# A change to a kernel

A Trainium2 kernel in raw Bass. Each change is traced through the code before it is run; then its result is given, and at the end why.

## The inputs

From the reference program:

~~~python
D_MODEL = 2048
BATCH = 1
SEQ = 1024
DEPTH = 1
DEC_BATCH = 8
DEC_SEQ = 16
PAST_LEN = 256
CHUNK = 64
EPS = 1e-6
HEADS_A = 8
KV_HEADS_A = 2
GROUP_A = HEADS_A // KV_HEADS_A
HEAD_DIM_A = 128
IDX_HEADS = 16
IDX_DIM = 64
TOPK_MAX = 256
Q_BLOCK = 128
HEADS_B = 8
DK_B = 128
DV_B = 128
CONV_W = 4
WIDTH_A = HEADS_A * HEAD_DIM_A
KV_WIDTH_A = KV_HEADS_A * HEAD_DIM_A
WIDTH_B = HEADS_B * DV_B
QKV_B = HEADS_B * (2 * DK_B + DV_B)
D_MIX = WIDTH_A + WIDTH_B
PROJ_SIZES = (WIDTH_A, KV_WIDTH_A, KV_WIDTH_A, WIDTH_A, IDX_HEADS * IDX_DIM, IDX_DIM, IDX_HEADS,
              QKV_B, WIDTH_B, HEADS_B, HEADS_B)
PROJ_TOTAL = sum(PROJ_SIZES)
IDX_SCALE = (IDX_HEADS * IDX_DIM) ** -0.5
kernel_name = 'dsa_gated_deltanet_parallel_stream'
_drawn_inputs = setup_inputs
def setup_inputs(seed: int = 0) -> dict:
    key = jax.random.key(seed)
    ks = jax.random.split(key, 16)
    f32 = jnp.float32
    x_prompt = jax.random.normal(ks[0], (BATCH, SEQ, D_MODEL), f32)
    x_sample = jax.random.normal(ks[1], (DEC_BATCH, DEC_SEQ, D_MODEL), f32)
    cache_k = jax.random.normal(ks[2], (DEPTH, DEC_BATCH, PAST_LEN, KV_HEADS_A, HEAD_DIM_A), f32)
    cache_v = jax.random.normal(ks[3], (DEPTH, DEC_BATCH, PAST_LEN, KV_HEADS_A, HEAD_DIM_A), f32)
    cache_idx_k = jax.random.normal(ks[4], (DEPTH, DEC_BATCH, PAST_LEN, IDX_DIM), f32)
    state_conv = jax.random.normal(ks[5], (DEPTH, DEC_BATCH, CONV_W - 1, QKV_B), f32)
    state_delta = 0.1 * jax.random.normal(ks[6], (DEPTH, DEC_BATCH, HEADS_B, DK_B, DV_B), f32)
    norm_w = 1.0 + 0.01 * jax.random.normal(ks[7], (DEPTH, D_MODEL), f32)
    w_in = jax.random.normal(ks[8], (DEPTH, D_MODEL, PROJ_TOTAL), f32) * (D_MODEL ** -0.5)
    conv_w = jax.random.normal(ks[9], (DEPTH, CONV_W, QKV_B), f32) * (CONV_W ** -0.5)
    a_log = jnp.log(jax.random.uniform(ks[10], (DEPTH, HEADS_B), f32, 1.0, 16.0))
    dt = jnp.exp(jax.random.uniform(ks[11], (DEPTH, HEADS_B), f32, jnp.log(1e-3), jnp.log(1e-1)))
    dt_bias = dt + jnp.log(-jnp.expm1(-dt))
    gnorm_w = 1.0 + 0.01 * jax.random.normal(ks[12], (DEPTH, DV_B), f32)
    w_out = jax.random.normal(ks[13], (DEPTH, D_MIX, D_MODEL), f32) * (D_MIX ** -0.5)
    final_norm_w = 1.0 + 0.01 * jax.random.normal(ks[14], (D_MODEL,), f32)
    return {'x_prompt': x_prompt, 'x_sample': x_sample, 'cache_k': cache_k, 'cache_v': cache_v,
            'cache_idx_k': cache_idx_k, 'state_conv': state_conv, 'state_delta': state_delta,
            'norm_w': norm_w, 'w_in': w_in, 'conv_w': conv_w, 'a_log': a_log, 'dt_bias': dt_bias,
            'gnorm_w': gnorm_w, 'w_out': w_out, 'final_norm_w': final_norm_w}
def setup_inputs(seed=0):
    import zlib
    import numpy as np
    out = dict(_drawn_inputs(seed))
    spreads = {}
    factors = {'norm_w': 3.025, 'gnorm_w': 8.0, 'final_norm_w': 5.557}
    for name, (base, spread) in spreads.items():
        noise = np.random.default_rng([zlib.crc32(name.encode()), seed]).standard_normal(out[name].shape)
        drawn = base * np.exp(spread * noise) if base else spread * noise
        out[name] = __import__('jax').numpy.asarray(drawn.astype(out[name].dtype))
    for name, factor in factors.items():
        out[name] = (out[name] * factor).astype(out[name].dtype)
    return out
~~~

## The kernel

This version passes the check below. Parts that the changes do not touch are left out, as marked.

~~~python
from contextlib import ExitStack
import concourse.bass as bass
from concourse import mybir
F32 = mybir.dt.float32
F32R = mybir.dt.float32r
BF16 = mybir.dt.bfloat16
ACT = mybir.ActivationFunctionType
ALU = mybir.AluOpType
AX_X = mybir.AxisListType.X
P = 128
D = 2048
KT = D // P
SEQ = 1024
DEC_B, DEC_T, PAST = 8, 16, 256
NT = SEQ // P
TILES = NT + 1
TOK = TILES * P
CHUNK = 64
EPS = 1e-6
H = 8
KV = 2
GROUP = H // KV
HD = 128
IH, ID = 16, 64
# ... lines 25 to 28 left out
C_Q, C_K, C_V, C_Z = 0, 1024, 1280, 1536
C_QI, C_KI, C_WI, C_B, C_ZB, C_AB = 2560, 3584, 3648, 3664, 6736, 7760
# ... lines 31 to 38 left out
NCH = 4
CK = KT // NCH
# ... lines 41 to 44 left out
def normalise_inputs(nc, io, hH, hL, ident):
    with ExitStack() as ctx:
# ... lines 47 to 52 left out
        SLOTS = 3
# ... lines 54 to 57 left out
        stat = sbt("stat", [P, SLOTS, 4])
        hf = [sbt(f"hf{i}", [P, 4, P]) for i in range(2)]
        turned = [ctx.enter_context(nc.psum_tensor(f"turned{i}", [P, 4, P], F32)) for i in range(4)]
        pw = ctx.enter_context(nc.psum_tensor("pw", [P, KT], F32))
        ident_ready, normw_loaded, normw_turned, normw_ready = map(
            sem, ["ident_ready", "normw_loaded", "normw_turned", "normw_ready"])
        x_loaded = [sem(f"x_loaded{i}") for i in range(SLOTS)]
        x_free, squared, meaned, rooted, scaled = map(sem, ["x_free", "squared", "meaned", "rooted", "scaled"])
        quad_turned, weighted, high_ready, low_ready = map(
            sem, ["quad_turned", "weighted", "high_ready", "low_ready"])
        xp = io["x_prompt"].rearrange("b (t p) d -> (b t) p d", p=P)
        xs = io["x_sample"].rearrange("b t d -> (b t) d")
        with nc.Block() as block:
# ... lines 71 to 78 left out
            def _(pool):
# ... lines 80 to 83 left out
                for q in range(4 * TILES):
                    t, j = divmod(q, 4)
                    pool.wait_ge(high_ready, q + 1)
                    cols = slice(t * P, (t + 1) * P)
                    pool.tensor_tensor(hL[:, 4 * j:4 * j + 4, cols], hf[q % 2][:, :, :],
                                       hH[:, 4 * j:4 * j + 4, cols].bitcast(F32), ALU.subtract).then_inc(low_ready, 1)
            @block.scalar
            def _(act):
                for t in range(TILES):
# ... lines 93 to 96 left out
                    nc.scalar.activation(squares[:, :], x[s][:, :], ACT.Square,
                                         accum_out=stat[:, s, 0:1]).then_inc(squared, 1)
                    act.wait_ge(meaned, 2 * (t + 1))
                    nc.scalar.activation(stat[:, s, 3:4], stat[:, s, 2:3], ACT.Sqrt).then_inc(rooted, 1)
                    act.wait_ge(rooted, t + 1)
                    nc.scalar.activation(x[s][:, :], x[s][:, :], ACT.Copy, scale=stat[:, s, 3:4]).then_inc(scaled, 1)
            @block.tensor
            def _(pe):
# ... lines 105 to 107 left out
                for q in range(4 * TILES):
                    t, j = divmod(q, 4)
                    pe.wait_ge(scaled, t + 1)
                    if q >= 4:
                        pe.wait_ge(weighted, q - 3)
# ... lines 113 to 117 left out
            def _(dve):
# ... lines 119 to 121 left out
                def statistics(t):
                    s = t % SLOTS
                    dve.wait_ge(squared, t + 1)
                    nc.vector.tensor_scalar(stat[:, s, 1:2], stat[:, s, 0:1], 1.0 / D, EPS, ALU.mult, ALU.add).then_inc(meaned, 1)
                    dve.wait_ge(meaned, 2 * t + 1)
                    nc.vector.reciprocal(stat[:, s, 2:3], stat[:, s, 1:2]).then_inc(meaned, 1)
                statistics(0)
                for q in range(4 * TILES):
# ... lines 130 to 133 left out
                    if q >= 2:
                        dve.wait_ge(low_ready, q - 1)
                    nc.vector.tensor_tensor(hf[q % 2][:, :, :], turned[q % 4][:, :, :],
                                            normw[:, 4 * j:4 * j + 4].unsqueeze(2).to_broadcast([P, 4, P]),
                                            ALU.mult).then_inc(weighted, 1)
                    dve.wait_ge(weighted, q + 1)
                    nc.vector.tensor_copy(hH[:, 4 * j:4 * j + 4, t * P:(t + 1) * P], hf[q % 2][:, :, :]).then_inc(high_ready, 1)
                dve.wait_ge(low_ready, 4 * TILES)
        return used
def project_and_select(nc, io, scratch, hH, hL, ident, done_with):
    with ExitStack() as ctx:
# ... lines 145 to 151 left out
        raw = [sbt(f"raw{c}", [P, CK, P]) for c in range(NCH)]
        wH = [sbt(f"wH{i}", [P, CK, P], F32R) for i in range(2)]
        wL = [sbt(f"wL{i}", [P, CK, P], F32R) for i in range(2)]
# ... lines 155 to 177 left out
        high_ready = sem("high_ready")
        low_ready = sem("low_ready")
        products = sem("products")
        evacuated, pt_stored = map(sem, ["evacuated", "pt_stored"])
        idx_loaded, q_loaded, tables = map(sem, ["idx_loaded", "q_loaded", "tables"])
        turned, turned_out, new_k_stored = map(sem, ["turned", "turned_out", "new_k_stored"])
        rel_done, relu_done, acc_done, picked, summed = map(
            sem, ["rel_done", "relu_done", "acc_done", "picked", "summed"])
        dve_step, mask_ready, mask_stored, kiw_loaded = map(sem, ["dve_step", "mask_ready", "mask_stored", "kiw_loaded"])
# ... lines 187 to 200 left out
        with nc.Block() as block:
            @block.sync
            def _(sp):
                def load_block(s, cols):
                    for c in range(NCH):
                        sp.wait_ge(low_ready, s * NCH + c + 1)
                        width = LAST_COLS if cols is None else P
                        src = (w_view[:, c * CK:(c + 1) * CK, FULL_BLOCKS * P:PROJ] if cols is None
                               else w_view[:, c * CK:(c + 1) * CK, bass.ds(cols, P)])
# ... lines 210 to 250 left out
            def _(pool):
                for old in done_with:
                    pool.sem_clear(old)
                pool.sem_inc(low_ready, CREDIT * NCH)
# ... lines 255 to 264 left out
                def low_parts(s):
                    for c in range(NCH):
                        pool.wait_ge(high_ready, s * NCH + c + 1)
                        pool.tensor_tensor(wL[c % 2][:, :, :], raw[c][:, :, :], wH[c % 2][:, :, :].bitcast(F32),
                                           ALU.subtract).then_inc(low_ready, 1)
# ... lines 270 to 274 left out
            def _(act):
                act.sem_inc(pt_stored, 16 * CREDIT)
                act.sem_inc(evacuated, 3 * CREDIT)
                def high_part(s, c):
                    act.wait_ge(w_loaded[c], s * 16 + 16)
                    act.wait_ge(products, s * STEPS + (3, 6, 7, 8)[c])
                    nc.scalar.activation(wH[c % 2][:, :, :], raw[c][:, :, :], ACT.Copy).then_inc(high_ready, 1)
                def block_steps(s, rows, cols, more=True):
# ... lines 283 to 287 left out
                    for g in range(3):
                        act.wait_ge(products, s * STEPS + 4 + g + STEPS * CREDIT)
                        nc.scalar.activation(ptbuf[0:rows, g * G3:(g + 1) * G3], bank[g][0:rows, 0:G3], ACT.Copy).then_inc(evacuated, 1)
                    act.wait_ge(evacuated, s * 3 + 3 + 3 * CREDIT)
                    act.dma_start(proj[cols, :], ptbuf[0:rows, :]).then_inc(pt_stored, 16)
# ... lines 293 to 304 left out
                for i, ((lo, hi), b0) in enumerate(zip(segs, base)):
                    if i == 1:
                        for half in range(2):
                            act.wait_ge(turned, half + 1)
                            n0, n1 = (0, 5) if half == 0 else (5, 9)
                            nc.scalar.activation(kiN[:, n0:n1, :], bank[3 + half][:, 0:(n1 - n0) * 80].rearrange("p (t c) -> p t c", c=80), ACT.Copy).then_inc(turned_out, 1)
                        for n in range(4):
                            act.wait_ge(turned, 3 + n)
                            nc.scalar.activation(kcT[:, 2 * n:2 * n + 2, 0:PAST], bank[(5, 6, 3, 4)[n]][0:ID, 0:512].rearrange("d (b s) -> d b s", b=2), ACT.Copy).then_inc(turned_out, 1)
                        act.wait_ge(turned, 7)
                        nc.scalar.activation(wbc[:, :, :], bank[7][:, 0:256].rearrange("p (a t) -> p a t", a=2), ACT.Copy, scale=IDX_SCALE).then_inc(turned_out, 1)
# ... lines 316 to 321 left out
                block_steps(FULL_BLOCKS, LAST_COLS, slice(FULL_BLOCKS * P, PROJ), more=False)
            @block.tensor
            def _(pe):
                pe.sem_inc(products, STEPS * CREDIT)
                def block_products(s, cols):
                    for c in range(NCH):
                        pe.wait_ge(low_ready, s * NCH + c + 1 + NCH * CREDIT)
                        for g in range(3):
                            if c == 0:
                                pe.wait_ge(evacuated, s * 3 + g + 1)
                            for k in range(CK):
                                kk = c * CK + k
                                tok = slice(g * G3, (g + 1) * G3)
                                first, end = c == 0 and k == 0, c == NCH - 1 and k == CK - 1
# ... lines 336 to 377 left out
                def prompt_index(i, t):
                    pe.wait_ge(idx_loaded, 16 * (5 + DEC_B))
                    pe.wait_ge(q_loaded, 16 * i)
                    for u, (hd, c) in enumerate(RELS[t], rel_base[t]):
                        pe.wait_ge(relu_done, u - BANKS_REL + 1)
                        width = min(512, (t + 1) * P - c)
                        rows = slice(hd % 2 * ID, hd % 2 * ID + ID)
                        pe.matmul(rel[u % BANKS_REL][:, 0:width], qi[i % 2][rows, hd // 2, :], kiT[rows, c:c + width],
# ... lines 386 to 445 left out
        self.sem, self.per = sem, per
# ... lines 447 to 454 left out
def prepare_heads(nc, io, scratch, keep, ident, done_with):
    with ExitStack() as ctx:
# ... lines 457 to 471 left out
        loaded, tabled, built, stepped, acted, turned, moved, stored = map(
            sem, ["loaded", "tabled", "built", "stepped", "acted", "turned", "moved", "stored"])
        gate_loaded, kv_loaded, summed, drained = map(sem, ["gate_loaded", "kv_loaded", "summed", "drained"])
# ... lines 475 to 479 left out
        with nc.Block() as block:
            @block.sync
            def _(sp):
# ... lines 483 to 496 left out
                for name, c in (("new_k", 0), ("new_v", 2 * P)):
                    sp.dma_start(io[name + "_prompt"].rearrange("a b (t p) k d -> p (a b t) (k d)", p=P), flat[:, 0:NT, c:c + 2 * P]).then_inc(stored, 16)
                    sp.dma_start(io[name + "_sample"].rearrange("a b t k d -> (a b t) (k d)"), flat[:, NT, c:c + 2 * P]).then_inc(stored, 16)
                sp.wait_ge(stored, 64)
                sp.wait_ge(loaded, 16 * 8)
            @block.gpsimd
            def _(pool):
# ... lines 504 to 522 left out
                chain(pool.tensor_scalar(K["dmT"][:, :, :], K["cum"][:, :, :], 1.0, -OUT_MASK, ALU.subtract, ALU.mult))
                chain(pool.tensor_scalar(K["dmN"][:, :, :], K["dmN"][:, :, :], 1.0, -OUT_MASK, ALU.subtract, ALU.mult))
# ... lines 525 to 538 left out
            def _(pe):
# ... lines 540 to 550 left out
                pe.wait_ge(stepped, 9)
# ... lines 552 to 557 left out
            def _(act):
                act.wait_ge(stepped, 3)
# ... lines 560 to 564 left out
                for t in range(TILES):
                    act.wait_ge(turned, t + 2)
                    nc.scalar.activation(kvN[:, t, :, :], bank[t % 4][:, :, :], ACT.Copy).then_inc(moved, 1)
                act.wait_ge(stepped, 11)
# ... lines 569 to 571 left out
                for t in range(NT):
                    last = nc.scalar.activation(K["vN"][:, t, :, :], kvN[:, t, 2:4, :], ACT.Copy)
                    last.then_inc(drained, 1)
            @block.vector
            def _(dve):
                n = [0]
                def chain(instruction):
                    n[0] += 1
                    instruction.then_inc(stepped, 1)
                    dve.wait_ge(stepped, n[0])
# ... lines 582 to 596 left out
                chain(nc.vector.tensor_tensor(wk[1][:, :, :], gcp[:, 1, :, :], wk[0][:, :, :], ALU.subtract))
# ... lines 598 to 656 left out
def run_heads(nc, io, scratch, keep, ident):
    with ExitStack() as ctx:
# ... lines 659 to 662 left out
        proj, mix = scratch["proj"], scratch["mix"]
# ... lines 664 to 709 left out
        gates_cur, squares, norms, rooted, scaled, kv_scaled = (signal(n, k) for n, k in (
            ("gates_cur", 1), ("squares", 1), ("norms", 5), ("rooted", 1), ("scaled", 1), ("kv_scaled", 3)))
# ... lines 712 to 749 left out
        with nc.Block() as block:
            @block.sync
            def _(sp):
                for sig in (mixa_stored, mixb_stored, state_stored, sm_stored, tail_stored, rows_loaded, x_loaded, qz_loaded, zb_loaded, s_loaded):
                    sp.sem_inc(sig.sem, sig.per)
                def load_x(h):
# ... lines 756 to 760 left out
                    for n in range(3):
                        rows = proj[bass.ds(h * P + (C_B + n * H * P), P), :]
                        sp.dma_start(xin[:, n, 3:], rows[:, 0:SEQ]).then_inc(x_loaded.sem, 16)
                        sp.dma_start(xsm[:, n, :, 3:], rows[:, SEQ:TOK].rearrange("p (b t) -> p b t", b=DEC_B)).then_inc(x_loaded.sem, 16)
# ... lines 765 to 779 left out
                def store(h):
                    wait(sp, sm_state, h, DEC_B)
                    sp.dma_start(io["new_delta_sample"].rearrange("a b h k v -> k (a h) b v")[:, bass.ds(h, 1), :, :].rearrange("k h b v -> k (h b) v"), Ss[:, :, :]).then_inc(sm_stored.sem, 16)
                    wait(sp, mixa_ready, h, NT)
                    sp.dma_start(mix[bass.ds(h * P, P), 0:SEQ], mixA[:, :]).then_inc(mixa_stored.sem, 16)
                def store_end(h):
# ... lines 786 to 788 left out
                    sp.dma_start(mix[bass.ds(h * P + H * P, P), :], mixB[:, :]).then_inc(mixb_stored.sem, 16)
# ... lines 790 to 793 left out
                with sp.Fori(0, H - 1) as h:
# ... lines 795 to 798 left out
                    store(h)
# ... lines 800 to 803 left out
                store(H - 1)
# ... lines 805 to 848 left out
            def _(act):
                for sig in (rows_ready, taps, silued, tails_ready, tails_out, nat_ready, squares, rooted, qk_ready, decay_ready, last_ready, wt_ready, uw_ready,
# ... lines 851 to 854 left out
                copy = lambda out, in_, **kw: nc.scalar.activation(out, in_, ACT.Copy, **kw)
                def rows(h, _k):
# ... lines 857 to 887 left out
                def root(h, _k):
                    wait(act, norms, h, 3)
                    do(ssq[:, 1, :, :], ssq[:, 2, :, :], ACT.Sqrt).then_inc(rooted.sem, 1)
# ... lines 891 to 929 left out
                def out_root(h, _k):
                    wait(act, o_norms, h, 3)
                    do(ssq[:, 2, :, 0], ssq[:, 1, :, 0], ACT.Sqrt).then_inc(o_rooted.sem, 1)
# ... lines 933 to 943 left out
                over_heads(act, {
                    "N_rows": rows, "N_tails": tails, "N_tap": tap, "N_silu": silu, "N_turn": natural,
                    "D_squares": head_squares, "D_norms": root, "D_turn": qk_out, "D_decay": decay, "D_level": level,
# ... lines 947 to 950 left out
            def _(pe):
# ... lines 952 to 954 left out
                def rows(h, _k):
# ... lines 956 to 1087 left out
                def sample_state(h, _k):
                    wait(pe, s_loaded, h, 16)
                    wait(pe, uw_ready, h, TILES)
                    for b in range(DEC_B):
                        tok = slice(b * DEC_T, (b + 1) * DEC_T)
# ... lines 1093 to 1128 left out
                def steps(kv):
                    return {
                        "N_rows": rows, "N_tails": tails, "N_turn": natural, "A_logits": logits_of(kv), "A_turn_p": turn_p,
# ... lines 1132 to 1141 left out
            def _(dve):
# ... lines 1143 to 1146 left out
                def conv(h, i):
# ... lines 1148 to 1153 left out
                    ys = y[:, n, SEQ:].rearrange("p (b t) -> p b t", b=DEC_B)
                    V.scalar_tensor_tensor(out=ys, in0=xsm[:, n, :, j:j + DEC_T], scalar=w, in1=ys, op0=ALU.mult, op1=ALU.add).then_inc(convolved.sem, 1)
                def rows(h, _k):
# ... lines 1157 to 1197 left out
                def unit(h, _k):
                    wait(dve, rooted, h, 1)
# ... lines 1200 to 1203 left out
                def decay(h, t):
# ... lines 1205 to 1212 left out
                    V.scalar_tensor_tensor(out=dd[t % 2][:, 0, :], in0=cum, scalar=gc, in1=K["dmT"][:, s, :], op0=ALU.subtract, op1=ALU.add).then_inc(diff_ready.sem, 1)
                    V.scalar_tensor_tensor(out=dd[t % 2][:, 1, :], in0=cum, scalar=gc, in1=K["dmN"][:, s, :], op0=ALU.subtract, op1=ALU.subtract, reverse1=True).then_inc(diff_ready.sem, 1)
# ... lines 1215 to 1221 left out
                def first(h, g):
# ... lines 1223 to 1225 left out
                    V.tensor_tensor(TU[:, lo:hi, 0, :], eye, Bm[0][:, lo:hi, :], ALU.subtract).then_inc(tu_first.sem, 1)
                    wait(dve, b0_turned, h, g + 1)
                    V.tensor_tensor(TU[:, lo:hi, 1, :], eye, quad(2 + g % 2)[:, 0:hi - lo, :], ALU.subtract).then_inc(tu_first.sem, 1)
                def level(h, s):
# ... lines 1230 to 1241 left out
                    V.tensor_tensor(TU[:, lo:hi, n0:, :], TU[:, lo:hi, n0:, :], z[:, :, n0:, :], ALU.subtract).then_inc(tu_ready.sem, 1)
                def sample_new(h, _k):
                    wait(dve, sm_back, h, 1)
                    V.tensor_tensor(vn[:, :], uw[:, NT, 0, :], big[:, 3, 0:P], ALU.subtract).then_inc(sm_vn.sem, 1)
# ... lines 1246 to 1257 left out
                def state(h, t):
# ... lines 1259 to 1263 left out
                    V.tensor_tensor(vn[:, :], uw[:, t, 0, :], big[:, 0, 0:P], ALU.subtract).then_inc(vn_ready.sem, 1)
# ... lines 1265 to 1288 left out
                over_heads(dve, {
                    "N_rows": rows, "N_conv": conv, "A_bias": bias, "A_values": values, "A_turn_o": turn_o,
# ... lines 1291 to 1300 left out
def attend_samples(nc, io, scratch, keep, ident):
    with ExitStack() as ctx:
# ... lines 1303 to 1306 left out
        proj, mix = scratch["proj"], scratch["mix"]
# ... lines 1308 to 1330 left out
        cache_loaded, q_loaded, z_loaded, v_loaded, tabled, stepped, silued = map(
            sem, ["cache_loaded", "qs_loaded", "zs_loaded", "v_loaded", "s_tabled", "s_stepped", "s_silued"])
        turned, moved, lg_done, lg_ready, bias_ready, exp_ready = map(
            sem, ["s_turned", "s_moved", "s_lg_done", "s_lg_ready", "s_bias_ready", "s_exp_ready"])
        p_turned, p_ready, pv_done, inv_ready, on_ready, on_turned, mixed, stored = map(
            sem, ["s_p_turned", "s_p_ready", "s_pv_done", "s_inv_ready", "s_on_ready", "s_on_turned", "s_mixed", "s_stored"])
        with nc.Block() as block:
            @block.sync
            def _(sp):
                sp.dma_start(kn[:, :, :, :], io["cache_k"].rearrange("a b (n p) k d -> p (a b) n (k d)", p=P)).then_inc(cache_loaded, 16)
                for k in range(KV):
                    for b in range(DEC_B):
                        at = SEQ + b * DEC_T
                        rows = slice(C_Q + k * GROUP * P, C_Q + (k + 1) * GROUP * P)
                        sp.dma_start(qs[:, k, b, :, :], proj[rows, at:at + DEC_T].rearrange("(g d) t -> d g t", d=P)).then_inc(q_loaded, 16)
# ... lines 1346 to 1351 left out
                sp.dma_start(mix[0:H * P, SEQ:].rearrange("(h d) t -> d h t", d=P), mixS[:, :, :]).then_inc(stored, 16)
                sp.wait_ge(stored, 16)
# ... lines 1354 to 1425 left out
            def _(act):
                for i in range(UNITS):
                    k, pair = divmod(i, PAIRS)
                    act.wait_ge(turned, i + 1)
                    nc.scalar.activation(kT[:, k, 2 * pair:2 * pair + 2, 0:PAST], bank[i % 4][:, :].rearrange("d (b s) -> d b s", b=2), ACT.Copy).then_inc(moved, 1)
                act.wait_ge(z_loaded, 16)
                nc.scalar.activation(zs[:, :, :], zs[:, :, :], ACT.Silu).then_inc(silued, 1)
                for i in range(UNITS):
                    act.wait_ge(bias_ready, i + 1)
                    nc.scalar.activation(lg[i % 2][:, :], lg[i % 2][:, :], ACT.Exp, scale=SCALE, bias=am[:, i, 1:2], accum_out=am[:, i, 2:3]).then_inc(exp_ready, 1)
                    act.wait_ge(p_turned, i + 1)
                    if i >= 2:
                        act.wait_ge(pv_done, i - 1)
                    nc.scalar.activation(pT[i % 2][:, 0:2, :], bank[2 + i % 2][:, 0:2 * P].rearrange("p (n c) -> p n c", n=2), ACT.Copy)
                    nc.scalar.activation(pT[i % 2][0:DEC_T, 2, :], bank[2 + i % 2][0:DEC_T, 2 * P:3 * P], ACT.Copy).then_inc(p_ready, 1)
            @block.vector
            def _(dve):
                n = [0]
                def chain(instruction):
                    n[0] += 1
                    instruction.then_inc(stepped, 1)
                    dve.wait_ge(stepped, n[0])
                V = nc.vector
                dve.wait_ge(tabled, 4 + 2 * DEC_B)
                chain(V.tensor_tensor(bval[:, 2, :], bval[:, 0, :], keep["segcol"][:, :], ALU.mult))
                chain(V.tensor_reduce(col[:, 0:1], bval[:, 2, :], AX_X, ALU.add))
                chain(V.tensor_tensor(bval[:, 2, :], bval[:, 1, :], keep["segcol"][:, :], ALU.mult))
                chain(V.tensor_reduce(col[:, 2:3], bval[:, 2, :], AX_X, ALU.add))
                chain(V.tensor_copy(col[:, 3:4], pcol[:, :]))
                chain(V.tensor_tensor(col[:, 1:2], col[:, 3:4], col[:, 0:1], ALU.subtract))
                chain(V.tensor_copy(rowf[:, :], row[:, :]))
                chain(V.tensor_scalar(rowf[:, :], rowf[:, :], col[:, 1:2], None, ALU.add))
                chain(V.scalar_tensor_tensor(out=rowf[:, :], in0=rowf[:, :], scalar=-1.0, in1=rowf[:, :], op0=ALU.mult, op1=ALU.min))
                for k in range(KV):
                    chain(V.tensor_scalar(alibi[:, k, :], rowf[:, :], col[:, 2:3], 2.0 ** (-8.0 * k * GROUP / H), ALU.mult, ALU.mult))
                def add(i):
                    dve.wait_ge(lg_done, i + 1)
                    if i >= 2:
                        dve.wait_ge(p_turned, i - 1)
                    V.tensor_tensor(lg[i % 2][:, :], bank[i % 2][:, 0:LS], alibi[:, i // PAIRS, :], ALU.add).then_inc(lg_ready, 1)
                    dve.wait_ge(lg_ready, i + 1)
                    chain(V.tensor_reduce(am[:, i, 0:1], lg[i % 2][:, :], AX_X, ALU.max))
                    V.tensor_scalar(am[:, i, 1:2], am[:, i, 0:1], -SCALE, None, ALU.mult).then_inc(bias_ready, 1)
                def gate(i):
                    k, pair = divmod(i, PAIRS)
                    dve.wait_ge(on_turned, i + 1)
                    out = mixS[:, k * GROUP:(k + 1) * GROUP, 2 * DEC_T * pair:2 * DEC_T * (pair + 1)].rearrange("d g (b t) -> d b g t", b=2)
                    z = zs[:, k * GROUP:(k + 1) * GROUP, 2 * DEC_T * pair:2 * DEC_T * (pair + 1)].rearrange("d g (b t) -> d b g t", b=2)
                    V.tensor_tensor(out, bank[6 + i % 2][:, 0:P].rearrange("d (b g t) -> d b g t", b=2, g=GROUP), z, ALU.mult).then_inc(mixed, 1)
                add(0)
                dve.wait_ge(silued, 1)
                for i in range(UNITS):
                    if i + 1 < UNITS:
                        add(i + 1)
                    if i:
                        gate(i - 1)
                    dve.wait_ge(exp_ready, i + 1)
                    V.reciprocal(am[:, i, 3:4], am[:, i, 2:3]).then_inc(inv_ready, 1)
                    dve.wait_ge(inv_ready, i + 1)
                    dve.wait_ge(pv_done, i + 1)
                    V.tensor_scalar(oN[i % 2][:, :], bank[4 + i % 2][:, 0:P], am[:, i, 3:4], None, ALU.mult).then_inc(on_ready, 1)
                gate(UNITS - 1)
THIRD_TILES = 3
NW = 512
def project_out(nc, io, scratch):
    with ExitStack() as ctx:
        def sbt(name, shape, dt=F32):
            return ctx.enter_context(nc.sbuf_tensor(name, shape, dt))
        def sem(name):
            return ctx.enter_context(nc.semaphore(name))
        mix = scratch["mix"]
        THIRDS = TILES // THIRD_TILES
        CB = D // NW
        QUARTERS = KT // CK
        CH = 4
        TT = THIRD_TILES * P
        raw = [sbt(f"oraw{i}", [P, CK, NW]) for i in range(2)]
        wH = [sbt(f"owH{i}", [P, CK, NW], F32R) for i in range(2)]
        wL = [sbt(f"owL{i}", [P, CK, NW], F32R) for i in range(2)]
        mraw = [sbt(f"mraw{i}", [P, KT // 4, TT]) for i in range(2)]
        mH = sbt("mH", [P, KT, TT], F32R)
        mL = sbt("mL", [P, KT, TT], F32R)
        x = [sbt(f"ox{i}", [P, THIRD_TILES, NW]) for i in range(2)]
        yv = sbt("yv", [P, THIRD_TILES, D])
        fw = sbt("fw", [P, D])
        squares = sbt("osquares", [P, D])
        stat = sbt("ostat", [P, THIRD_TILES, 4])
        bank = [ctx.enter_context(nc.psum_tensor(f"ob{i}", [P, NW], F32)) for i in range(2 * THIRD_TILES)]
        w_loaded = [sem(f"ow_loaded{i}") for i in range(2)]
# ... lines 1515 to 1521 stand in the diff
        xp = io["x_prompt"].rearrange("b (t p) d -> p (b t) d", p=P)
        xs = io["x_sample"].rearrange("b t d -> (b t) d")
# ... lines 1524 to 1546 stand in the diff
                    cols = slice(c * NW, (c + 1) * NW)
                    if r < THIRDS - 1:
                        sp.dma_start(x[i % 2][:, :, :], xp[:, r * THIRD_TILES:(r + 1) * THIRD_TILES, cols]).then_inc(x_loaded[i % 2], 16)
                    else:
                        sp.dma_start(x[i % 2][:, 0:THIRD_TILES - 1, :], xp[:, r * THIRD_TILES:NT, cols]).then_inc(x_loaded[i % 2], 16)
                        sp.dma_start(x[i % 2][:, THIRD_TILES - 1, :], xs[:, cols]).then_inc(x_loaded[i % 2], 16)
            @block.gpsimd
# ... lines 1554 to 1565 stand in the diff
                        n += 1
# ... lines 1567 to 1610 stand in the diff
                            if ch == 0 and i >= 2:
                                pe.wait_ge(added, THIRD_TILES * (i - 2) + t + 1)
                            for k in range(CK):
                                kk = ch * CK + k
                                a = slice(t * P, (t + 1) * P)
                                first, end = kk == 0, kk == KT - 1
                                pe.matmul(o, mL[:, kk, a], wH[n % 2][:, k, :], start=first, stop=False)
                                pe.matmul(o, mH[:, kk, a], wL[n % 2][:, k, :], start=False, stop=False)
                                last = pe.matmul(o, mH[:, kk, a], wH[n % 2][:, k, :], start=False, stop=end)
                        last.then_inc(chunk_used, 1)
                        n += 1
            @block.vector
# ... lines 1623 to 1629 stand in the diff
                    for t in range(THIRD_TILES):
# ... lines 1631 to 1636 stand in the diff
                            V.tensor_tensor_reduce(out=squares[:, :], in0=yv[:, t, :], in1=yv[:, t, :], scale=1.0, scalar=0.0, op0=ALU.mult, op1=ALU.add, accum_out=stat[:, t, 0:1]).then_inc(squared, 1)
                            dve.wait_ge(squared, k + 1)
                            V.tensor_scalar(stat[:, t, 1:2], stat[:, t, 0:1], 1.0 / D, EPS, ALU.mult, ALU.add).then_inc(stepped, 1)
                            dve.wait_ge(stepped, 2 * k + 1)
                            V.reciprocal(stat[:, t, 2:3], stat[:, t, 1:2]).then_inc(stepped, 1)
                        for t in range(THIRD_TILES):
                            k = r * THIRD_TILES + t
                            dve.wait_ge(rooted, k + 1)
                            V.scalar_tensor_tensor(out=yv[:, t, :], in0=yv[:, t, :], scalar=stat[:, t, 3:4], in1=fw[:, :], op0=ALU.mult, op1=ALU.mult).then_inc(weighted, 1)
INPUTS = ["x_prompt", "x_sample", "cache_k", "cache_v", "cache_idx_k", "state_conv", "state_delta", "norm_w", "w_in",
          "conv_w", "a_log", "dt_bias", "gnorm_w", "w_out", "final_norm_w"]
OUTPUTS = [("y_prompt", (1, SEQ, D)), ("y_sample", (DEC_B, DEC_T, D)),
           ("new_k_prompt", (1, 1, SEQ, KV, HD)), ("new_v_prompt", (1, 1, SEQ, KV, HD)), ("new_idx_k_prompt", (1, 1, SEQ, ID)),
           ("new_conv_prompt", (1, 1, 3, 3 * H * HD)), ("new_delta_prompt", (1, 1, H, HD, HD)),
           ("new_k_sample", (1, DEC_B, DEC_T, KV, HD)), ("new_v_sample", (1, DEC_B, DEC_T, KV, HD)),
           ("new_idx_k_sample", (1, DEC_B, DEC_T, ID)), ("new_conv_sample", (1, DEC_B, 3, 3 * H * HD)),
           ("new_delta_sample", (1, DEC_B, H, HD, HD))]
def build(nc, io):
    scratch = {
        "proj": nc.dram_tensor("proj_scratch", (PROJ, TOK), F32, kind="Internal").ap(),
        "mask": nc.dram_tensor("mask_scratch", (NT, P, SEQ), BF16, kind="Internal").ap(),
        "sample_mask": nc.dram_tensor("sample_mask_scratch", (P, LS), BF16, kind="Internal").ap(),
        "mix": nc.dram_tensor("mix_scratch", (2 * H * P, TOK), F32, kind="Internal").ap(),
    }
    with ExitStack() as ctx:
        ident = ctx.enter_context(nc.sbuf_tensor("ident", [P, P], F32))
        with ExitStack() as inner:
            hH = inner.enter_context(nc.sbuf_tensor("hH", [P, KT, TOK], F32R))
            hL = inner.enter_context(nc.sbuf_tensor("hL", [P, KT, TOK], F32R))
            done_with = normalise_inputs(nc, io, hH, hL, ident)
            done_with = project_and_select(nc, io, scratch, hH, hL, ident, done_with)
        with ExitStack() as inner:
            keep = kept_tensors(nc, inner)
            prepare_heads(nc, io, scratch, keep, ident, done_with)
            run_heads(nc, io, scratch, keep, ident)
            attend_samples(nc, io, scratch, keep, ident)
        project_out(nc, io, scratch)
def kernel(**inputs):
    import numpy as np
    from concourse import bacc
    from concourse.bass_utils import run_bass_kernel_spmd
    nc = bacc.Bacc("TRN2", target_bir_lowering=False, num_devices=1)
    arrays, io = {}, {}
    for name in INPUTS:
        a = np.ascontiguousarray(inputs[name])
        arrays["in_" + name] = a
        io[name] = nc.dram_tensor("in_" + name, a.shape, mybir.dt.from_np(a.dtype), kind="ExternalInput").ap()
    for name, shape in OUTPUTS:
        io[name] = nc.dram_tensor("out_" + name, shape, F32, kind="ExternalOutput").ap()
    build(nc, io)
    result = run_bass_kernel_spmd(nc, [arrays], core_ids=[0])
    return tuple(result.results[0]["out_" + name] for name, _ in OUTPUTS)
~~~

## The check

Each version is built for the chip and then run in the instruction-level simulator with its race detector on. The run must end, and the outputs must be finite and agree with the reference within bounds. A version can fail by a data race, a semaphore race, a deadlock, NaN or inf, wrong values, a read of memory that it has not written, or a refusal by the build. The simulator fills memory that was never written with NaN and refuses most reads of bytes that still belong to an earlier tile.

## Change 1, to the kernel above

~~~diff
--- before.py
+++ after.py
@@ -1515,7 +1515,7 @@
         x_loaded = [sem(f"ox_loaded{i}") for i in range(2)]
         m_loaded = [sem(f"m_loaded{i}") for i in range(2)]
         fw_loaded = sem("fw_loaded")
-        high_ready, low_ready, m_ready, chunk_used = map(sem, ["ohigh_ready", "olow_ready", "m_ready", "ochunk_used"])
+        high_ready, low_ready, mhigh_ready, mlow_ready, chunk_used = map(sem, ["ohigh_ready", "olow_ready", "mhigh_ready", "mlow_ready", "ochunk_used"])
         block_done, added, squared, stepped, rooted, scaled, weighted, stored = map(
             sem, ["block_done", "added", "osquared", "ostepped", "orooted", "oscaled", "oweighted", "ystored"])
         w_view = io["w_out"].rearrange("a (k p) n -> (a p) k n", p=P)
@@ -1524,23 +1524,34 @@
         yp = io["y_prompt"].rearrange("b (t p) d -> p (b t) d", p=P)
         ys = io["y_sample"].rearrange("b t d -> (b t) d")
         units = [(r, c) for r in range(THIRDS) for c in range(CB)]
+        def quarter(j):
+            return slice(j % QUARTERS * CK, (j % QUARTERS + 1) * CK)
+        def split_before(n):
+            r, ch = (n + 2) // (CB * CH), (n + 2) % (CB * CH)
+            if n < CH:
+                return [n] if n >= 0 else []
+            return [r * QUARTERS + ch] if 0 < r < THIRDS and ch < QUARTERS else []
         with nc.Block() as block:
             @block.sync
             def _(sp):
                 sp.dma_start(fw[:, :], io["final_norm_w"].rearrange("(a d) -> a d", a=1).to_broadcast([P, D])).then_inc(fw_loaded, 16)
                 n = 0
+                def load_mix(j):
+                    r, q = j // QUARTERS, j % QUARTERS
+                    if j >= 2:
+                        sp.wait_ge(mlow_ready, j - 1)
+                    rows = slice(q * CK * P, (q + 1) * CK * P)
+                    sp.dma_start(mraw[j % 2][:, :, :], mix[rows, r * TT:(r + 1) * TT].rearrange("(k p) t -> p k t", p=P)).then_inc(m_loaded[j % 2], 16)
                 for i, (r, c) in enumerate(units):
-                    if c == 0:
-                        for q in range(QUARTERS):
-                            j = r * QUARTERS + q
-                            if j >= 2:
-                                sp.wait_ge(m_ready, 2 * (j - 1))
-                            rows = slice(q * CK * P, (q + 1) * CK * P)
-                            sp.dma_start(mraw[j % 2][:, :, :], mix[rows, r * TT:(r + 1) * TT].rearrange("(k p) t -> p k t", p=P)).then_inc(m_loaded[j % 2], 16)
                     for ch in range(CH):
+                        if n < 2:
+                            load_mix(n)
                         if n >= 2:
                             sp.wait_ge(low_ready, n - 1)
                         sp.dma_start(raw[n % 2][:, :, :], w_view[:, ch * CK:(ch + 1) * CK, c * NW:(c + 1) * NW]).then_inc(w_loaded[n % 2], 16)
+                        for j in split_before(n - 1):
+                            if j + 2 < THIRDS * QUARTERS:
+                                load_mix(j + 2)
                         n += 1
                     if i >= 2:
                         sp.wait_ge(added, THIRD_TILES * (i - 1))
@@ -1554,12 +1565,6 @@
             def _(pool):
                 n = 0
                 for i, (r, c) in enumerate(units):
-                    if c == 0:
-                        for q in range(QUARTERS):
-                            j = r * QUARTERS + q
-                            pool.wait_ge(m_ready, 2 * j + 1)
-                            ks = slice(q * CK, (q + 1) * CK)
-                            pool.tensor_tensor(mL[:, ks, :], mraw[j % 2][:, :, :], mH[:, ks, :].bitcast(F32), ALU.subtract).then_inc(m_ready, 1)
                     for ch in range(CH):
                         pool.wait_ge(high_ready, n + 1)
                         pool.tensor_tensor(wL[n % 2][:, :, :], raw[n % 2][:, :, :], wH[n % 2][:, :, :].bitcast(F32), ALU.subtract).then_inc(low_ready, 1)
@@ -1567,44 +1572,43 @@
             @block.scalar
             def _(act):
                 n = 0
-                def finish(r):
-                    for t in range(THIRD_TILES):
-                        k = r * THIRD_TILES + t
-                        act.wait_ge(stepped, 2 * (k + 1))
-                        nc.scalar.activation(stat[:, t, 3:4], stat[:, t, 2:3], ACT.Sqrt).then_inc(rooted, 1)
-                        act.wait_ge(weighted, k + 1)
-                        dst = yp[:, k, :] if k < NT else ys
-                        act.dma_start(dst, yv[:, t, :]).then_inc(stored, 16)
-                    if r == THIRDS - 1:
-                        act.wait_ge(stored, 16 * TILES)
+                def root(k):
+                    act.wait_ge(stepped, 2 * (k + 1))
+                    t = k % THIRD_TILES
+                    nc.scalar.activation(stat[:, t, 3:4], stat[:, t, 2:3], ACT.Sqrt).then_inc(rooted, 1)
+                def store(k):
+                    act.wait_ge(weighted, k + 1)
+                    act.dma_start(yp[:, k, :] if k < NT else ys, yv[:, k % THIRD_TILES, :]).then_inc(stored, 16)
                 def high(n):
                     act.wait_ge(w_loaded[n % 2], 16 * (n // 2 + 1))
                     if n >= 2:
                         act.wait_ge(chunk_used, n - 1)
                     nc.scalar.activation(wH[n % 2][:, :, :], raw[n % 2][:, :, :], ACT.Copy).then_inc(high_ready, 1)
                 for i, (r, c) in enumerate(units):
-                    if c == 0:
-                        if r:
-                            act.wait_ge(chunk_used, CH * i)
-                        for q in range(QUARTERS):
-                            j = r * QUARTERS + q
+                    for ch in range(CH):
+                        for j in split_before(n):
                             act.wait_ge(m_loaded[j % 2], 16 * (j // 2 + 1))
-                            if j:
-                                act.wait_ge(m_ready, 2 * j)
-                            ks = slice(q * CK, (q + 1) * CK)
-                            nc.scalar.activation(mH[:, ks, :], mraw[j % 2][:, :, :], ACT.Copy).then_inc(m_ready, 1)
-                    for ch in range(CH):
+                            if n >= CH:
+                                act.wait_ge(chunk_used, n - 1)
+                            nc.scalar.activation(mH[:, quarter(j), :], mraw[j % 2][:, :, :], ACT.Copy).then_inc(mhigh_ready, 1)
                         high(n)
+                        behind = n - r * CB * CH
+                        if r and 1 <= behind <= THIRD_TILES:
+                            root((r - 1) * THIRD_TILES + behind - 1)
+                        if r and 2 <= behind <= THIRD_TILES + 1:
+                            store((r - 1) * THIRD_TILES + behind - 2)
                         n += 1
-                    if c == CB - 1:
-                        finish(r)
+                for k in range(TILES - THIRD_TILES, TILES):
+                    root(k)
+                    store(k)
+                act.wait_ge(stored, 16 * TILES)
             @block.tensor
             def _(pe):
                 n = 0
                 for i, (r, c) in enumerate(units):
-                    if c == 0:
-                        pe.wait_ge(m_ready, 2 * QUARTERS * (r + 1))
                     for ch in range(CH):
+                        if c == 0:
+                            pe.wait_ge(mlow_ready, r * QUARTERS + ch + 1)
                         pe.wait_ge(low_ready, n + 1)
                         for t in range(THIRD_TILES):
                             o = bank[i % 2 * THIRD_TILES + t][:, :]
@@ -1623,7 +1627,16 @@
             def _(dve):
                 dve.wait_ge(fw_loaded, 16)
                 V = nc.vector
+                def split_low(n):
+                    for j in split_before(n):
+                        dve.wait_ge(mhigh_ready, j + 1)
+                        V.tensor_tensor(mL[:, quarter(j), :], mraw[j % 2][:, :, :], mH[:, quarter(j), :].bitcast(F32), ALU.subtract).then_inc(mlow_ready, 1)
+                for n in range(CH):
+                    split_low(n)
                 for i, (r, c) in enumerate(units):
+                    if c == CB - 1:
+                        for n in range(CH * i + 2, CH * i + 5):
+                            split_low(n)
                     dve.wait_ge(x_loaded[i % 2], 16 * (i // 2 + 1) if r < THIRDS - 1 else 16 * (CB * (THIRDS - 1) // 2 + 2 * (i // 2 - CB * (THIRDS - 1) // 2 + 1)))
                     if r and c == 0:
                         dve.wait_ge(stored, 16 * THIRD_TILES * r)
@@ -1631,6 +1644,7 @@
                         dve.wait_ge(chunk_used, CH * (i + 1))
                         V.tensor_tensor(yv[:, t, c * NW:(c + 1) * NW], bank[i % 2 * THIRD_TILES + t][:, :], x[i % 2][:, t, :], ALU.add).then_inc(added, 1)
                     if c == CB - 1:
+                        split_low(CH * i + 5)
                         for t in range(THIRD_TILES):
                             k = r * THIRD_TILES + t
                             dve.wait_ge(added, THIRD_TILES * (i + 1))
~~~

### Trace

1. The hunks in order, with KT=16, CK=4, QUARTERS=4, CH=4, CB=4, THIRDS=3, 12 units, chunks n=0..47 and quarters j=0..11.
 - Semaphores: `m_ready` becomes `mhigh_ready` and `mlow_ready`, one more in total.
 - Helpers `quarter(j)` and `split_before(n)` are added.
 - SP: mix loads into `mraw[j % 2]` move between weight loads.
 - Pool: loses the mL subtraction.
 - ACT: mH copies move before `high(n)`; `finish` becomes `root` and `store`, spread over the next third's chunks.
 - PE: waits `mlow_ready` per chunk when c==0.
 - DVE: `split_low` writes mL at four places in the last unit of a third, and four times at the start.

2. Does `split_before` name every quarter once? n=0..3 gives j=0..3, and n=-1 gives nothing. For n≥4, divmod(n+2,16) is used: n=14 gives r=1, ch=0, j=4; 15, 16, 17 give 5, 6, 7; n=30..33 give 8..11. n=4..13 has r=0, so nothing; n=18..29 has ch≥4; n=46 gives r=3, so nothing. All twelve appear once.

3. Does SP load all of them in order? `load_mix(n)` at n<2 gives j=0 and 1. `split_before(n - 1)` then gives j+2: at n=1..4 loads 2..5, at n=15..18 loads 6..9, at n=31 and 32 loads 10 and 11; n=33 and 34 would name 12 and 13, which the bound excludes.

4. mraw reuse: can load j+2 overwrite a slot still read? `sp.wait_ge(mlow_ready, j - 1)` with index j+2 waits j+1, meaning DVE has finished subtraction j. That subtraction followed `mhigh_ready >= j+1`, so ACT's read is done as well. ACT waits `16 * (j // 2 + 1)`: j=8 waits 80, and slot 0 has received loads 0, 2, 4, 6, 8. Only one load per slot semaphore is in flight, since the next is behind mlow, so the partial-increment mixing that the Trainium skill's DMA page warns of cannot occur.

5. mH overwritten while PE reads it? At n=14 ACT waits `chunk_used >= 13`, so chunks 0..12 are finished; quarter 0 was last read by chunk 12 (c=3, ch=0). At n=15, 16, 17 the waits 14, 15, 16 cover chunks 13, 14, 15, the last readers of quarters 1, 2, 3. At n=33 the wait is 32, covering chunk 31. The increment sits on the last matmul of a chunk, and the Trainium skill's TensorE page states that matmuls start and complete in program order. ACT's overwrite also needs DVE's earlier read of that quarter finished: PE waited for its mlow before the third's first use.

6. mL overwritten early? DVE writes after `mhigh_ready >= j+1`, behind the same chunk wait on ACT. PE chunk 13 reads quarter 1 while quarter 0 is written: disjoint bytes.

7. Does PE read quarters before they exist? At c==0 it waits `r * QUARTERS + ch + 1`: chunk 0 waits 1, chunk 3 waits 4, chunk 16 waits 5, chunk 19 waits 8, chunk 35 waits 12. mlow follows mhigh, so mH is covered. Later units of the third reuse the same data.

8. Startup deadlock? SP issues mix 0, raw 0, mix 1, raw 1, then stops for mlow 1. ACT copies j=0, runs `high(0)`, copies j=1, runs `high(1)`; DVE, past `fw_loaded`, produces mlow 1 and 2. SP then issues mix 2, raw 2 (needing low_ready 1), mix 3. ACT at n=2 copies j=2, and `high(2)` waits chunk_used 1; PE chunk 0 needs mlow 1 and low_ready 1, both reachable. At n=4 SP waits mlow 4 for mix 5; ACT's n=3 copy needs mix 3, already issued. Progress holds.

9. Deadlock around the first third's end? DVE unit 3 starts with n=14: mhigh 5. ACT needs chunk 12, which needs adds of unit 1 only. DVE then gives mlow 5; SP, after raw 15, waits exactly that before mix 6. n=15: mhigh 6, mix 5 having been loaded at SP n=4. n=16: mhigh 7 needs mix 6 and chunk 14. SP then issues x for unit 3 (added ≥6), raw 16, and mix 7 at mlow 6. DVE adds unit 3 after chunk 15; `split_low(17)` needs mhigh 8, which needs mix 7 and `high(16)`. ACT performs that copy before `root(0)`, because behind=1 is handled after `high(17)`. SP's mix 9 waits mlow 8, after raw 18. No cycle appears.

10. The moved finish: at n=17 `root(0)` waits stepped 2. DVE computes all statistics, then waits rooted 1, 2, 3. At n=18 ACT does `root(1)`, `store(0)`; at 19 `root(2)`, `store(1)`; at 20 `store(2)`. `high(20)` needs chunk 18, whose mlow 7 exists and whose bank wait is unit 2's adds. DVE unit 4 waits stored 48, but nothing through n=20 needs unit 4's adds: PE unit 5 needs added 12, already reached in unit 3. SP's x for unit 4 needs added 9. So store(2) is issued and DVE resumes.

11. Second boundary: mix 8 and 9 are loaded at SP n=17 and 18; DVE n=30 needs chunk 28, whose bank needs unit 5 adds. Mix 10 waits mlow 9, mix 11 waits mlow 10, both from splits before the unit 7 adds. In r=2, n=33..36 give root 3..5 and store 3..5. In unit 11 the `split_low(46..49)` calls are empty. The tail does root and store for 6, 7, 8 with stepped 14, 16, 18, then stored 144.

12. Is yv or stat reused while in use? yv of the next third is written after `stored >= 16 * THIRD_TILES * r`, 48 or 96, all the stores issued so far. The stat columns are rewritten only after DVE passed rooted for the previous third. Weighted counts one per tile, so store k at weighted k+1 reads its finished row.

13. The removed pool block: do wL and raw lose an order? Pool waits high_ready n+1, and `high(n)` waits chunk_used n-1, freeing wH and wL of chunk n-2. raw reload waits low_ready n-1. Both stand.

14. Operands: DVE takes mraw and a bitcast mH, both full-partition SBUF tiles, writing F32R mL of [128,4,384]. The normalisation already lets DVE write F32R through `tensor_copy`, and the subtraction is arithmetically the same. Whether one extra semaphore shifts allocation onto one left nonzero lies in lines left out; only the first two phases' lists show clears. The Trainium skill gives 256 semaphores on the core, of which some are reserved, and the printed lines show no exhaustion.

15. No step ended in a failure. The riskiest new access is ACT's early mH write at n=14..17 while PE still finishes the old third; `act.wait_ge(chunk_used, n - 1)` closes it exactly. The forecast is a pass, with a small residue for the unseen semaphore allocation.

Verdict before the run: it passes the check (chance of passing: 88 in 100).

### Result

The version passed the check.

## Why change 1 passed

A near version deadlocked:

~~~text
DeadlockException: Deadlock detected!
simulate(): machine quiescent with 19 timeline(s) still parked — deadlock:
  core 0 I-11484: parked on SemWait { wait: SyncWait { sync_type: semaphore, id: 108, ant_name: Some("mlow_ready"), wait_mode: sem_ge_imm, wait_value: Some(7), wait_reg: None }, receive_overhead_ns: 0 }
  core 0 I-11606: parked on SemWait { wait: SyncWait { sync_type: semaphore, id: 111, ant_name: Some("ohigh_ready"), wait_mode: sem_ge_imm, wait_value: Some(17), wait_reg: None }, receive_overhead_ns: 35 }
[cut]
~~~

From that version to this one:

~~~diff
--- before.py
+++ after.py
@@ -1573,14 +1573,11 @@
             def _(act):
                 n = 0
-                def finish(r):
-                    for t in range(THIRD_TILES):
-                        k = r * THIRD_TILES + t
-                        act.wait_ge(stepped, 2 * (k + 1))
-                        nc.scalar.activation(stat[:, t, 3:4], stat[:, t, 2:3], ACT.Sqrt).then_inc(rooted, 1)
-                        act.wait_ge(weighted, k + 1)
-                        dst = yp[:, k, :] if k < NT else ys
-                        act.dma_start(dst, yv[:, t, :]).then_inc(stored, 16)
-                    if r == THIRDS - 1:
-                        act.wait_ge(stored, 16 * TILES)
+                def root(k):
+                    act.wait_ge(stepped, 2 * (k + 1))
+                    t = k % THIRD_TILES
+                    nc.scalar.activation(stat[:, t, 3:4], stat[:, t, 2:3], ACT.Sqrt).then_inc(rooted, 1)
+                def store(k):
+                    act.wait_ge(weighted, k + 1)
+                    act.dma_start(yp[:, k, :] if k < NT else ys, yv[:, k % THIRD_TILES, :]).then_inc(stored, 16)
                 def high(n):
                     act.wait_ge(w_loaded[n % 2], 16 * (n // 2 + 1))
@@ -1596,7 +1593,14 @@
                             nc.scalar.activation(mH[:, quarter(j), :], mraw[j % 2][:, :, :], ACT.Copy).then_inc(mhigh_ready, 1)
                         high(n)
+                        behind = n - r * CB * CH
+                        if r and 1 <= behind <= THIRD_TILES:
+                            root((r - 1) * THIRD_TILES + behind - 1)
+                        if r and 2 <= behind <= THIRD_TILES + 1:
+                            store((r - 1) * THIRD_TILES + behind - 2)
                         n += 1
-                    if c == CB - 1:
-                        finish(r)
+                for k in range(TILES - THIRD_TILES, TILES):
+                    root(k)
+                    store(k)
+                act.wait_ge(stored, 16 * TILES)
             @block.tensor
             def _(pe):
~~~

The riskiest place is the end of a third, where ACT and DVE each wait on the other. DVE puts its splits for `CH * i + 2` to `CH * i + 5` ahead of its statistics. In unit 3 it therefore needs `mhigh_ready` 7 and 8 before its first `stepped` increment. Those two increments come from ACT's copies at n=16 and n=17.

This version keeps `root` behind them. `if r and 1 <= behind <= THIRD_TILES` first holds at n=17, after that chunk's copy and `high(17)`, so ACT asks for `stepped` 2 only once `mhigh_ready` 8 is on its way. `store` trails by one chunk, and nothing ACT needs through n=20 depends on unit 4's adds, which wait for `stored` 48.

In the near version `finish(r)` ran right after `high(15)`. ACT waited for `stepped` 2 with `mhigh_ready` at 6, while DVE waited for 7 in `split_low(16)`. The message fits: no `high(16)` means `ohigh_ready` stays at 16, and the wait for 17 is Pool's. The wait for `mlow_ready` 7 is likely SP's for mix 8, with six subtractions done. The ACT and DVE waits fall in the cut part. The deciding rule is from the code: each engine's waits hold back its own later instructions.

On a chip. No chip run of this version is shown, and a pass in the simulator leaves that open.

The trace in hindsight. Steps 9 and 10 decided it: step 9 says ACT performs the quarter 7 copy "before `root(0)`, because behind=1 is handled after `high(17)`", the ordering that the near version lacks. Step 10 then shows that stores 0 to 2 are issued before ACT needs anything that depends on unit 4's adds. Step 15 names the early mH write as riskiest; that order is real and closed, but the near version broke on the `finish` wait.

Step 14 has one false count: "only the first two phases' lists show clears". The print shows one `sem_clear` loop, in `project_and_select`, over the list from `normalise_inputs`; `prepare_heads` takes a list, but no clear of it is printed. That step rested on left-out lines about semaphore allocation, and the pass settles its doubt for the simulator.

To carry over. When end-of-block work is kept or moved on one engine while another engine's prefetch for the next block moves ahead of the results it needs, check that no wait on those results stands before the increments that the prefetch needs.
